# A change to a kernel

A Trainium2 kernel in raw Bass. Each change is traced through the code before it is run; then its result is given, and at the end why.

## The inputs

From the reference program:

~~~python
D_MODEL = 1024
BATCH = 1
SEQ = 512
DEPTH = 2
N_EVEN = (DEPTH + 1) // 2
N_ODD = DEPTH // 2
D_FF = 2816
POOL_WINDOWS = (2, 4, 8, 16)
POOL_GROUPS = len(POOL_WINDOWS)
POOL_DIM = D_MODEL // 2
POOL_GROUP_DIM = POOL_DIM // POOL_GROUPS
MLA_HEADS = 8
QK_NOPE_DIM = D_MODEL // 16
QK_ROPE_DIM = D_MODEL // 32
QK_HEAD_DIM = QK_NOPE_DIM + QK_ROPE_DIM
V_HEAD_DIM = D_MODEL // 16
Q_LORA_RANK = 3 * D_MODEL // 8
KV_LORA_RANK = D_MODEL // 4
ROPE_THETA = 10000.0
Q_BLOCK = 128
MIX_IN_EVEN = POOL_DIM + Q_LORA_RANK + KV_LORA_RANK + QK_ROPE_DIM
MIX_OUT_EVEN = POOL_DIM + MLA_HEADS * V_HEAD_DIM
CONV_DIM = D_MODEL
CONV_WIDTH = 3
NORM_EPS = 1e-6
DEPTH_2 = 1
MIX_WIDTH = D_MODEL
FNET_WIDTH = MIX_WIDTH // 2
FNET_GROUPS = 4
FNET_GROUP_DIM = FNET_WIDTH // FNET_GROUPS
HEAD_DIM = 64
N_Q_HEADS = (MIX_WIDTH - FNET_WIDTH) // HEAD_DIM
N_KV_HEADS = 2
GQA_GROUP = N_Q_HEADS // N_KV_HEADS
ATTN_WIDTH = N_Q_HEADS * HEAD_DIM
KV_WIDTH = N_KV_HEADS * HEAD_DIM
GRID_W = 64
def setup_inputs(seed=0):
    out = dict(first_inputs(seed))
    for name, value in second_inputs(seed + 1).items():
        if name != "x":
            out[name + "_2"] = value
    return out
def setup_inputs(seed=0):
    import zlib
    import numpy as np
    out = dict(_drawn_inputs(seed))
    spreads = {}
    factors = {'a_q_a_norm': 8.0,
     'a_kv_a_norm': 5.697,
     'a_q_head_norm': 8.0,
     'a_k_head_norm': 8.0,
     'ffn1_norm_2': 4.35,
     'mix_norm_2': 3.957,
     'fnet_b_2': 29.45,
     'q_norm_2': 8.0,
     'k_norm_2': 8.0,
     'ffn2_norm_2': 4.732}
    for name, (base, spread) in spreads.items():
        noise = np.random.default_rng([zlib.crc32(name.encode()), seed]).standard_normal(out[name].shape)
        drawn = base * np.exp(spread * noise) if base else spread * noise
        out[name] = __import__('jax').numpy.asarray(drawn.astype(out[name].dtype))
    for name, factor in factors.items():
        out[name] = (out[name] * factor).astype(out[name].dtype)
    return out
~~~

## The kernel

This version passes the check below. Parts that the changes do not touch are left out, as marked.

~~~python
from collections import namedtuple
from contextlib import ExitStack
import numpy as np
import concourse.bass as bass
from concourse import mybir
from concourse.alu_op_type import AluOpType as ALU
F = mybir.dt.float32
R = mybir.dt.float32r
ACT = mybir.ActivationFunctionType
AX = mybir.AxisListType.X
T = 512
D = 1024
KT = D // 128
EPS = 1e-6
CAP = 1024
N_RAW = 8
N_RING = 4
PLAIN = (0, 1, 2)
GROUPED = 2560
DOWN = ((0, 2, 4), (2, 4, 4), (4, 6, 4), (6, 7, 8), (7, 8, 8))
FIRST = ((0, 128), (128, 256), (256, 512), (512, 768), (768, 1024))
REST = ((0, 256), (256, 512), (512, 768), (768, 1024))
# ... lines 23 to 40 left out
    def up(self, *names):
        self.n += 1
        self.also(*names)
        return self.sem
# ... lines 45 to 50 left out
    def wait_ge(self, event, name):
        if name is HERE:
            value = event.n
        elif isinstance(name, int):
            value = name
        elif self.counting:
            value = event.value.get(name, 1)
        else:
            value = event.value[name]
        if value > self.seen.get(event, 0):
            self.seen[event] = value
            self.e.wait_ge(event.sem, value)
class Counting:
    def wait_ge(self, *a, **k):
        return self
    def then_inc(self, *a, **k):
        return self
# ... lines 68 to 73 left out
def chunks(w, k0, k1, n0, n1, per=None):
    n = n1 - n0
    per = per or min(4, CAP // n)
    got = []
    for k in range(k0, k1, per * 128):
        top = min(k1, k + per * 128)
        full, rest = divmod(top - k, 128)
        cut = k + full * 128
        assert rest in (0, 64)
# ... lines 83 to 89 left out
def chunks_rest(wg, wu, parts):
    f = wg.shape[1]
    n = f - GROUPED
    return [([(0, (0, n), 0, rows_of(wg, k0, k1, GROUPED, f)), (0, (n, 2 * n), 0, rows_of(wu, k0, k1, GROUPED, f))],
             2 * n, (k1 - k0) // 128) for k0, k1 in parts]
def chunks_ffn(s, wg, wu, wd):
    got = chunks_rest(wg, wu, FIRST if s == 1 else REST)
    for n0 in range(0, GROUPED, 512):
        blocks = {}
        for kh in range(2):
            for name, w, k0 in (("B11", wg, 0), ("B12", wu, 0), ("B21", wg, 512), ("B22", wu, 512)):
                k = k0 + 256 * kh
# ... lines 102 to 120 stand in the diff
        r = min(allowed, key=lambda slot: (ring.get(slot, -1), slot))
        units.append(Unit(width, nk, r, ring.get(r), ahead, source, total))
        ring[r] = len(units) - 1
# ... lines 124 to 130 stand in the diff
        if first and s in AFTER_MIXER:
# ... lines 132 to 157 stand in the diff
    got += chunks_ffn(1, a["ffn1_w_gate"][0], a["ffn1_w_up"][0], a["ffn1_w_down"][0])
    wi = a["a_w_in"][0]
    for n0, n1 in ((0, 256), (256, 512), (896, 1024), (1024, 1184), (512, 768), (768, 896)):
        got += chunks(wi, 0, D, n0, n1, 8 if n1 - n0 == 128 else 4)
    got += chunks(a["a_w_pool"][0].rearrange("g c d -> (g c) d"), 0, 512, 0, 128)
    for n0 in (0, 512):
        got += chunks(a["a_w_kv_up"][0], 0, 256, n0, n0 + 512)
    got += chunks(a["a_w_q_up"][0], 0, 384, 0, 288)
    got += chunks(a["a_w_out"][0], 0, 512, 0, 256)
    for n0, n1 in ((288, 576), (576, 768)):
        got += chunks(a["a_w_q_up"][0], 0, 384, n0, n1)
    for k0 in (0, 512):
        for n0 in range(256 if k0 == 0 else 0, D, 256):
# ... lines 171 to 174 left out
        for part in (1, 2, 0):
# ... lines 176 to 190 left out
def build(nc, a, out):
    ctx = ExitStack()
    with ctx:
        def sem(name):
            return ctx.enter_context(nc.semaphore(name))
# ... lines 196 to 201 left out
        mm, whi, act, wlo, dve, pool = (Event(sem(n)) for n in ("mm", "whi", "act", "wlo", "dve", "pool"))
        raw_in = [Event(sem(f"raw_in{i}")) for i in range(N_RAW)]
        par_in, gain_in, out_in = Event(sem("par_in")), Event(sem("gain_in")), Event(sem("out_in"))
        x_in = [Event(sem(f"x_in{t}")) for t in range(KT)]
        X = sb("X", [128, KT, T], F)
        Xh = sb("Xh", [128, KT, T], R)
        Xl = sb("Xl", [128, KT, T], R)
        raw = [sb(f"raw{i}", [128, CAP], F) for i in PLAIN]
# ... lines 210 to 227 left out
        small = [sb(f"small{i}", [128, 4], F) for i in range(2)]
        r4 = [sb(f"r4{i}", [128, 4], F) for i in range(2)]
        pairs = [ctx.enter_context(nc.psum_tensor(f"pair{i}", [128, 2, 512], F)) for i in range(4)]
        banks = [pairs[i // 2][:, i % 2, :] for i in range(8)]
# ... lines 232 to 238 left out
        loads, units, release, sums_before = plan(weight_stream(a))
# ... lines 240 to 244 left out
        Sf = [at(f"Sf{j}", [128, 4, 256], F, 4096 * j) for j in range(4)]
        Sh = [at(f"Sh{j}", [128, 4, 256], R, 45056 + 8192 * j) for j in range(4)]
        Sl = [at(f"Sl{j}", [128, 4, 256], R, 49152 + 8192 * j) for j in range(4)]
        part = [at(f"part{j}", [128, CAP], F, 77824 + 4096 * j) for j in range(2)]
# ... lines 249 to 255 left out
        U2 = nc.alloc_sbuf_tensor_at("U2", [128, 2, T], F, offset=rb_at)
        U3 = nc.alloc_sbuf_tensor_at("U3", [128, 2, T], F, offset=diag_at)
        def Hh(k):
            return Hh0[:, k, :] if k < 16 else Hh16[:, k - 16, :] if k < 20 else Hh20[:, k - 20, :]
# ... lines 260 to 348 left out
        def exp_args(m, k):
            if m.causal:
                return {"bias": m.nb[:, k:k + 1], "scale": asc[:, k % 4, k // 4:k // 4 + 1]}
            return {"bias": m.mx[:, k:k + 1]}
        bank_of = {}
        class BankRing:
            def __init__(self, free):
                self.free_banks = list(free)
            def take(self, name, among=range(8)):
                bank_of[name] = next((b for b in self.free_banks if b in among), self.free_banks[0])
                self.free_banks.remove(bank_of[name])
                return bank_of[name]
            def free(self, name):
                self.free_banks.append(bank_of[name])
# ... lines 363 to 370 stand in the diff
            name = {3: "ffn2_0", 4: "ffn1_1", 6: "ffn2_1", 7: "ffn1_2", 9: "ffn2_2"}.get(s)
            return col(name, k) if name else gain0[:, k:k + 1]
        def last_block(s):
            return FFN[s][0] - 128 * 21
        def tensor_program(e, w):
            mm.n = 0
            used = [0]
            held = {}
            def take(b, name):
                before, held[b] = held.get(b), name
                for event in (act, dve):
                    if ("read", before) in event.value:
                        w.wait_ge(event, ("read", before))
                return banks[b]
            def chunk():
                n = used[0]
                used[0] += 1
                w.wait_ge(whi, ("w", n))
                w.wait_ge(wlo, ("w", n))
# ... lines 390 to 402 left out
            def proj(outs, widths, kt, hi, lo, ready, hooks):
                into = [take(*o) for o in outs]
                k = 0
                while k < kt:
                    n, h, l, nk = chunk()
                    for kk in range(nk):
                        last = k + kk == kt - 1
# ... lines 410 to 420 left out
            def nothing():
# ... lines 422 to 434 left out
            def stats(s, ba=6, bb=7):
                def sums():
                    squares_summed(ba, ("stat", s), acc[(s - 1) % 2], ("sq", s - 1))
                def spread():
                    bank = take(bb, ("rb", s))
                    w.wait_ge(dve, ("diag", s))
                    w.wait_ge(act, "ones")
                    e.matmul(bank[:, :], onesR[:, :], diag[:, 0, :], start=True, stop=False)
                    e.matmul(bank[:, :], onesR[:, :], diag[:, 1, :], start=False, stop=True).then_inc(mm.up(("rb", s)), 1)
                return sums, spread
            def residual(s, tile_bank, hi, lo, kt, ready):
                for t0, t1, _ in DOWN:
                    proj([(tile_bank(t), ("down", s, t)) for t in range(t0, t1)], [128] * (t1 - t0), kt, hi, lo, ready, None)
            def last_tile(s, half):
                rows = []
                def sums(part):
# ... lines 451 to 463 left out
                for part, (q0, q1) in enumerate(HALVES):
                    name = ("down", s, 7, part)
                    bank = take(LAST[part][0], name)
                    for k in range(22):
                        if k == len(rows):
                            _, h, l, nk = chunk()
# ... lines 470 to 473 left out
                        else:
                            mm3(bank[:, q0:q1], h[:, kk, :], l[:, kk, :], Hh(k)[:, q0:q1], Hl[:, k, q0:q1], k == 0, k == 21,
                                *([name] if k == 21 else []))
                        if part == 1 and k == 6:
                            sums(0)
                        if part == 1 and k == 14:
                            factors(0)
                sums(1)
                factors(1)
            def take_pair(p, name):
                for b in (2 * p, 2 * p + 1):
                    take(b, name)
# ... lines 486 to 492 stand in the diff
                    e.transpose(bank[0:rows, 128 * t:128 * t + 128], H[:, k, t, 0:rows], ident).then_inc(
                        mm.up(("turn", s, k)), 1)
# ... lines 495 to 502 stand in the diff
                    for kk in range(nk):
                        last = k + kk == KT - 1
                        ready(k + kk)
                        for t in range(4):
                            sl = slice(128 * t, 128 * t + 128)
                            names = [("rest", s, t)] if last else []
                            if kk == nk - 1 and t == 3:
                                names.append(("used", u))
                            mm3(into[t][:, 0:2 * n], Xh[:, k + kk, sl], Xl[:, k + kk, sl], h[:, kk, :], l[:, kk, :],
                                k + kk == 0, last, *names)
                    k += nk
                    if hooks:
                        hooks.pop(0)()
            def product(s, g, into, name, lh, ll, kh0, column, start, between=None):
                for kh in range(2):
                    if kh and between:
                        between()
                    u, h, l, _ = chunk()
                    for kk in range(2):
                        k, end = kh0 + 2 * kh + kk, kh == 1 and kk == 1
                        for i in range(2):
                            sl = slice(column + 128 * i, column + 128 * i + 128)
                            names = [("used", u)] if kk and i else []
                            if end and i:
                                names.append((name, s, g))
                            mm3(into[:, i, :], lh[:, k, sl], ll[:, k, sl], h[:, kk, :], l[:, kk, :],
                                start and kh == 0 and kk == 0, end, *names, again=not start)
            def ffn(s):
                rest(s)
                def made(j):
                    w.wait_ge(act, ("Sh", s, j))
                    w.wait_ge(dve, ("Sl", s, j))
# ... lines 535 to 556 stand in the diff
                        for kk in range(nk):
                            if t0 == 0 and k + 2 < 22:
                                turn_hidden(s, k + 2)
                            w.wait_ge(act, ("hh", s, k))
                            w.wait_ge(dve, ("hl", s, k))
                            for i, bank in enumerate(into):
                                sl = slice(128 * i, 128 * i + 128)
                                names = [("down", s, t0 + i)] if k == 21 else []
                                if kk == nk - 1 and i == len(into) - 1:
                                    names.append(("used", u))
                                if k == 21 and half:
                                    mm2(bank[:, :], h[:, kk, sl], l[:, kk, sl], Hh(k), *names)
# ... lines 569 to 573 left out
            def token_major(b, name, srcs, h, l, width, n=None):
                bank = take(b, name)
                for k, (xh, xl) in enumerate(srcs):
                    last = k == len(srcs) - 1
                    mm3(bank[:, 0:width], xh, xl, h[:, k, 0:width], l[:, k, 0:width], k == 0, last,
                        *([name] if last else []), *([("used", n)] if last and n is not None else []))
            def turn(b, name, srcs, rows=128):
                bank = take(b, name)
                for t, src in enumerate(srcs):
                    e.transpose(bank[0:rows, t * 128:(t + 1) * 128], src, ident).then_inc(mm.up(name), 1)
            def first_half(s, t, ks=range(4)):
                if ks[0] == 0 and t % 2 == 0:
                    held["out"] = chunk()
                n, h, l, _ = held["out"]
# ... lines 588 to 596 left out
            def second_half(s, pair, ks):
                if ks[0] == 0:
                    held["pair", pair] = chunk()
                n, h, l, _ = held["pair", pair]
                into = []
# ... lines 602 to 616 left out
            def attention(m, prepare, fill):
                s = m.s
                free = ring[0].free
                def scores(k):
                    h, i = divmod(k, 4)
                    n, q = m.cols(k), slice(128 * (k % 4), 128 * (k % 4) + 128)
                    qh, ql, kh, kl = qk(m, h)
# ... lines 624 to 632 left out
                    else:
                        e.matmul(bank[:, :], qh[:, q], kl, start=True, stop=False)
                        e.matmul(bank[:, :], qh[:, q], kh, start=False, stop=True).then_inc(mm.up(("score", s, k)), 1)
                def output(h, part):
# ... lines 637 to 644 left out
                    for j in js:
# ... lines 646 to 649 left out
                        last = [("out", s, h), ("out", s, h, part)] if j == js[-1] else []
# ... lines 651 to 704 left out
            def mixer_mla(s):
                hooks = [nothing, *stats(s)]
# ... lines 707 to 793 left out
            def mixer_fnet(s):
                hooks = [nothing, *stats(s, 3, 4)]
                ready = x_ready(s)
                for blk, width in enumerate((256, 512)):
                    into = [4 * (1 - blk) + t for t in range(4)]
                    k0 = 0
                    while k0 < KT:
                        n, h, l, nk = chunk()
                        for t in range(4):
# ... lines 803 to 805 left out
                            for k in range(nk):
                                kk = k0 + k
                                ready(kk)
                                last = kk == KT - 1
# ... lines 810 to 818 left out
                n, h, l, _ = chunk()
                for g in range(4):
# ... lines 821 to 823 left out
                    for j in range(4):
                        sl, c = slice(128 * j, 128 * j + 128), slice(128 * (j // 2), 128 * (j // 2) + 128)
                        last = [("chan", s, g)] if j == 3 else []
# ... lines 827 to 845 left out
                def over_tokens(g):
# ... lines 847 to 849 left out
                    for j in range(4):
                        n, h, l, _ = over[j // 2]
# ... lines 852 to 862 left out
                def later():
                    over_tokens(3)
                    n, h, l, _ = chunk()
# ... lines 866 to 886 left out
        def scalar_program(e, w):
            act.n = whi.n = 0
            split, used, squares = [0], [0], [0]
            def high():
# ... lines 891 to 896 left out
                else:
                    i = units[n].source[1]
                    w.wait_ge(raw_in[loads[i].slot], ("w", i))
                if units[n].before is not None:
                    w.wait_ge(mm, ("used", units[n].before))
                e.activation(part_of(n, wh), source_of(n), ACT.Copy).then_inc(whi.up(("w", n)), 1)
            def use(chunks=1):
                for _ in range(chunks):
                    used[0] += 1
                    while split[0] < len(units) and split[0] - units[split[0]].ahead < used[0]:
                        high()
            def square(src, dst=None, scale=1.0, view=lambda b: b[:, :]):
                if dst is None:
# ... lines 910 to 913 left out
                    e.activation(view(sq[c % 2]), src, ACT.Square, scale=scale).then_inc(act.up(("square", c)), 1)
                else:
                    e.activation(dst, src, ACT.Square).then_inc(act.up(), 1)
            def x_square(s, t):
                if t == 0 and s >= 2:
                    w.wait_ge(mm, ("stat", s - 1))
                square(X[:, t, :], acc[s % 2][:, :] if t == 0 else None)
            def x_high(s, t, gain, *free):
# ... lines 922 to 924 left out
                e.activation(Xh[:, t, :], X[:, t, :], ACT.Copy, scale=col(gain, t)).then_inc(act.up(("xh", s, t)), 1)
            def copy(dst, src, *names, scale=1.0):
                e.activation(dst, src, ACT.Copy, scale=scale).then_inc(act.up(*names), 1)
# ... lines 928 to 934 left out
            def residual(s, kt, gain):
                for t0, t1, per in DOWN if s < 9 else DOWN[0:-1]:
                    if t0 > 0 or s == 5:
                        use(-(-kt // per))
                    for t in range(t0, t1):
                        if gain:
                            x_high(s, t, gain, "xused", s)
                        w.wait_ge(dve, ("x", s, t))
                        x_square(s, t)
            def hidden_high(s, k):
                rows = last_block(s) if k == 21 else 128
# ... lines 946 to 957 stand in the diff
                    w.wait_ge(dve, ("C21", s, g))
                    e.activation(U3[:, i, :], U3[:, i, :], ACT.Silu, scale=r4[s % 2][:, 2 + i:3 + i]).then_inc(
                        act.up(("silu", s, g, 2 + i)), 1)
            def ffn(s):
                f, gain = FFN[s]
                n = f - GROUPED
                use(2 if s == 1 else 1)
                if s > 1:
                    begin(s)
                for k in range(4):
                    if s > 1:
# ... lines 969 to 1000 stand in the diff
                            hidden_high(s, 0)
                            hidden_high(s, 1)
                if s == 1:
                    constants()
                for k in range(22):
# ... lines 1006 to 1011 left out
                residual(s, 22, gain)
            def attention(m, prepare, fill):
                s = m.s
                def exponentials(k):
                    n, P = m.cols(k), m.P[k % len(m.P)]
                    w.wait_ge(dve, ("nb", s, k))
                    if k >= len(m.P):
                        w.wait_ge(mm, ("turn", s, k - len(m.P)))
# ... lines 1020 to 1022 left out
                    e.activation(P[:, 0:n], banks[bank_of["score", s, k]][:, 0:n], ACT.Exp, **exp_args(m, k),
                                 accum_out=m.L[:, k:k + 1]).then_inc(act.up(("exp", s, k), ("read", ("score", s, k))), 1)
# ... lines 1025 to 1031 left out
                def turned_high(k):
                    w.wait_ge(mm, ("turn", s, k))
                    w.wait_ge(mm, ("out", s, k // 4 - 1, k % 4 // 2) if k >= 4 else ("ahead", s))
                    copy(turned(m, k)[0], banks[bank_of["turn", s, k]][:, 0:m.cols(k)].rearrange("p (c q) -> p c q", q=128),
                         ("turned", s, k))
                def put(h):
                    rows, g = m.q_rows(h), 4 + h // 2
# ... lines 1039 to 1077 left out
            def mixer_mla(s):
# ... lines 1079 to 1118 left out
                for c in range(2):
                    use()
                    for t in range(4):
# ... lines 1122 to 1125 left out
                        w.wait_ge(pool, ("r4", s, "kv"))
                        copy(aktm[:, t, hs, 0:64], v4[:, :, 0:64], ("knope", s, c, t), scale=r1)
                        square(v4[:, :, 0:64], None, r1, lambda b: b[:, 0:256].rearrange("p (h c) -> p h c", h=4))
                        copy(aVh[:, t, vs].rearrange("p (h c) -> p h c", h=4), v4[:, :, 64:128], ("v", s, t), ("vh", s, c, t),
                             scale=r1)
# ... lines 1131 to 1177 left out
            def mixer_fnet(s):
                begin(s)
                use(2)
                for blk in range(2):
# ... lines 1182 to 1185 left out
                    for t in range(4):
                        bank = banks[4 * (1 - blk) + t]
                        w.wait_ge(mm, ("tok", s, blk, t))
                        if blk == 0:
                            k2, v2 = (bank[:, o:o + 128].rearrange("p (h c) -> p h c", h=2) for o in (0, 128))
                            w.wait_ge(pool, ("r4", s))
# ... lines 1192 to 1272 left out
            for part, (q0, q1) in enumerate(HALVES):
                w.wait_ge(dve, ("x", 9, 7, part))
                e.activation(fsq[:, q0:q1], X[:, 7, q0:q1], ACT.Square).then_inc(act.up(("fsq", part)), 1)
        def vector_program(e, w):
            dve.n = wlo.n = 0
            split, used, sums = [0], [0], [0]
# ... lines 1279 to 1281 left out
            def add(n):
                a, b, op = units[n].sum
                for where, i in (a, b):
                    if where == "raw":
                        w.wait_ge(raw_in[loads[i].slot], ("w", i))
                w.wait_ge(dve, HERE)
                e.tensor_tensor(half_of(units[n].source), half_of(a), half_of(b), op).then_inc(dve.up(("t", n)), 1)
            def low():
# ... lines 1290 to 1295 left out
                w.wait_ge(whi, ("w", n))
                if units[n].before is not None:
                    w.wait_ge(mm, ("used", units[n].before))
                e.tensor_tensor(part_of(n, wl), source_of(n), part_of(n, wh).bitcast(F), ALU.subtract).then_inc(
                    wlo.up(("w", n)), 1)
            def use(chunks=1):
                for _ in range(chunks):
                    used[0] += 1
                    while split[0] < len(units) and split[0] - units[split[0]].ahead < used[0]:
                        low()
            def tt(dst, a, b, op, *names):
                e.tensor_tensor(dst, a, b, op).then_inc(dve.up(*names), 1)
            def stt(dst, a, scalar, b, op0, op1, *names):
                e.scalar_tensor_tensor(dst, a, scalar, b, op0, op1).then_inc(dve.up(*names), 1)
# ... lines 1310 to 1320 left out
            def reduce_square(dst, n, c0):
# ... lines 1322 to 1324 left out
                e.tensor_reduce(dst, sq[c % 2][:, 0:n].rearrange("p (h c) -> p h c", c=c0), AX, ALU.add).then_inc(
# ... lines 1326 to 1334 left out
            def add_to_x(s, t, bank, product, name):
                w.wait_ge(mm, product)
                tt(X[:, t, :], bank[:, :], X[:, t, :], ALU.add, name, ("read", product))
            def variance(dst, b, n, product, *names):
                w.wait_ge(mm, product)
                ts(dst[:, :], banks[b][:, 0:4], 1.0 / n, EPS, ALU.mult, ALU.add, ("read", product), *names)
            def norm(s, b=6):
                variance(small[s % 2], b, D, ("stat", s), ("var", s))
                w.wait_ge(pool, ("r4", s))
# ... lines 1344 to 1355 left out
            def residual(s, tile_bank, kt, factor, gain):
                for t0, t1, per in DOWN if s < 9 else DOWN[0:-1]:
                    if t0 > 0 or s == 5:
                        use(-(-kt // per))
                    for t in range(t0, t1):
                        w.wait_ge(mm, ("down", s, t))
                        stt(X[:, t, :], banks[tile_bank(t)][:, :], factor, X[:, t, :], ALU.mult, ALU.add, ("x", s, t),
                            ("read", ("down", s, t)))
                        if gain:
                            x_low(s, t, gain, "xused", s)
# ... lines 1366 to 1372 stand in the diff
            def gate(s, g, first):
                for i in range(2):
                    t = first + i
                    h = H[:, 4 * g:4 * g + 4, t, :]
                    a = (U2 if first == 0 else U3)[:, i, :].rearrange("p (k f) -> p k f", k=4)
# ... lines 1378 to 1386 stand in the diff
                    if n == 256:
                        stt(H[:, 20:22, t, :], bank[:, n:2 * n].rearrange("p (k f) -> p k f", k=2), r4[s % 2][:, t:t + 1],
                            a.rearrange("p (k f) -> p k f", k=2), ALU.mult, ALU.mult, *names)
                    else:
                        stt(H[:, 20, t, :], bank[:, n:n + 128], r4[s % 2][:, t:t + 1], a[:, 0:128], ALU.mult, ALU.mult)
                        stt(H[:, 21, t, 0:n - 128], bank[:, n + 128:2 * n], r4[s % 2][:, t:t + 1], a[:, 128:n], ALU.mult,
                            ALU.mult, *names)
            def hidden(g, first):
                return H[:, 4 * g:4 * g + 4, first:first + 2, :].rearrange("p k t f -> p t k f")
            def blocks(ap):
                return ap[:, :, :].rearrange("p t (k f) -> p t k f", k=4)
            def ffn(s):
                f, gain = FFN[s]
# ... lines 1400 to 1431 stand in the diff
                            gate(s, g - 1, 0)
# ... lines 1433 to 1454 stand in the diff
                            wlo.also(("grouped", s))
                            hidden_low(s, 0)
                            hidden_low(s, 1)
                for k in range(22):
                    if k % 4 == 0:
                        use()
                    if k + 2 < 22:
# ... lines 1462 to 1468 stand in the diff
                    w.wait_ge(mm, ("score", s, k))
                    e.tensor_reduce(m.mx[:, k:k + 1], banks[bank_of["score", s, k]][:, 0:m.cols(k)], AX, ALU.max, negate=True).then_inc(
                        dve.up(("nb", s, k)), 1)
                def invert(k):
                    w.wait_ge(act, ("exp", s, k))
                    e.reciprocal(m.Li[:, k:k + 1], m.L[:, k:k + 1]).then_inc(dve.up(("inv", s, k)), 1)
# ... lines 1475 to 1483 left out
                def put(h):
                    rows, g = m.q_rows(h), 4 + h // 2
# ... lines 1486 to 1509 left out
                for k in range(36):
                    last = m.causal and k + m.ahead == 31
# ... lines 1512 to 1540 left out
            def mixer_mla(s):
# ... lines 1542 to 1623 left out
                e.tensor_reduce(assr[:, :], akrs[:, :, :], AX, ALU.add).then_inc(dve.up(), 1)
# ... lines 1625 to 1667 left out
                w.wait_ge(pool, ("r4", s, "q"))
# ... lines 1669 to 1720 left out
            def mixer_conv(s):
                begin(s)
                r = rb[s % 2][:, :]
                for m in range(KT):
# ... lines 1725 to 1737 left out
                    w.wait_ge(mm, ("hh", s, m))
# ... lines 1739 to 1912 left out
            def last_add(part):
                q = slice(*HALVES[part])
                w.wait_ge(mm, ("down", 9, 7, part))
                stt(X[:, 7, q], banks[LAST[part][0]][:, q], 0.5, X[:, 7, q], ALU.mult, ALU.add, ("x", 9, 7, part))
            def last_norm(part):
                w.wait_ge(mm, ("stat", 10, part))
                ts(small[part][:, 0:2], banks[LAST[part][1]][:, 0:2], 1.0 / D, EPS, ALU.mult, ALU.add, ("var", 10, part))
                w.wait_ge(pool, ("r4", 10, part))
# ... lines 1921 to 1937 left out
        def gpsimd_program(e, w):
            pool.n = 0
            def tt(dst, a, b, op, *names):
                e.tensor_tensor(dst, a, b, op).then_inc(pool.up(*names), 1)
# ... lines 1942 to 2019 left out
            def mixer_fnet(s):
# ... lines 2021 to 2025 left out
                def rotate(dst, n, *names):
                    c = turns[0]
                    turns[0] += 1
                    A, B = (b[c % 2][:, 0:n * 64].rearrange("p (h c) -> p h c", c=64) for b in (gra, grb))
                    w.wait_ge(dve, ("rotate", s, c))
                    if len(dst.shape) == 4:
                        A, B = (bc(v, 2, [128, n, 2, 64]) for v in (A, B))
# ... lines 2033 to 2052 left out
            for s in range(1, 10):
                {2: mixer_mla, 5: mixer_conv, 8: mixer_fnet}.get(s, norm)(s)
                pool.also(("end", s))
            for part in range(2):
                inverse_root(r4[part][:, 0:2], small[part][:, 0:2], [2], ("r4", 10, part), ("var", 10, part))
        def sync_program(e, w):
            for event in (*raw_in, *x_in, par_in, gain_in, out_in):
                event.n = 0
# ... lines 2061 to 2072 stand in the diff
                for row, (c0, c1), k0, src in moves:
                    dst = raw[r][row:row + src.shape[0], 0:nk * width].rearrange("p (k n) -> p k n", n=width)
                    e.dma_start(dst[:, k0:k0 + src.shape[1], c0:c1], src).then_inc(raw_in[r].sem, 16)
                    raw_in[r].n += 16
                raw_in[r].also(("w", n))
            def load_x(t):
                e.dma_start(X[:, t, :], a["xT"][t * 128:(t + 1) * 128, :]).then_inc(x_in[t].sem, 16)
# ... lines 2080 to 2107 left out
        def _(e):
            sync_program(e, Waits(e, False))
        @block.tensor
        def _(e):
            tensor_program(e, Waits(e, False))
        @block.scalar
        def _(e):
            scalar_program(e, Waits(e, False))
        @block.vector
        def _(e):
            vector_program(e, Waits(e, False))
        @block.gpsimd
        def _(e):
# ... lines 2121 to 2152 left out
def kernel(**inputs):
# ... lines 2154 to 2159 left out
    def rows(v):
        return np.broadcast_to(v.reshape(1, -1), (128, v.size))
    one = np.ones(32, np.float32)
    small = dict(consts)
# ... lines 2164 to 2191 left out
~~~

## The check

Each version is built for the chip and then run in the instruction-level simulator with its race detector on. The run must end, and the outputs must be finite and agree with the reference within bounds. A version can fail by a data race, a semaphore race, a deadlock, NaN or inf, wrong values, a read of memory that it has not written, or a refusal by the build. The simulator fills memory that was never written with NaN and refuses most reads of bytes that still belong to an earlier tile.

## Change 1, to the kernel above

~~~diff
--- before.py
+++ after.py
@@ -102,19 +102,19 @@
                 blocks[name, kh] = ([(0, (0, 512), 0, rows_of(w, k, k + 256, n0, n0 + 512))], 512, 2)
         got.append((s, n0 == 0, blocks))
     return got + chunks_down(wd, wg.shape[1])
-LOADS = (("B22", 0), ("B12", 0), ("B22", 1), ("B12", 1), ("B11", 0), ("B11", 1), ("B21", 0), ("B21", 1))
-UNITS = ("t3", "B11", "t2", "t1", "t4", "B22", "B21")
-LAST_USE = {"B11": 6, "B12": 6, "B22": 10, "B21": 12}
-LEAD = 2
+LOADS = (("B11", 0), ("B12", 0), ("B11", 1), ("B12", 1), ("B22", 0), ("B22", 1), ("B21", 0), ("B21", 1))
+UNITS = ("B11", "t1", "t2", "t3", "t4", "B22", "B21")
+LAST_USE = {"B12": 2, "B11": 6, "B22": 10, "B21": 12}
 AFTER_MIXER = (3, 6, 9)
 def plan(stream):
     loads, units, release = [], [], []
     holder, ring = {}, {}
     free_at = {r: -1.0 for r in range(N_RAW)}
-    def load(chunk, allowed, until, last):
+    sums = {}
+    def load(chunk, allowed, last):
         r = min(allowed, key=lambda slot: (free_at[slot], slot))
         loads.append(Load(*chunk, r, holder.get(r)))
-        holder[r], free_at[r] = len(loads) - 1, until
+        holder[r], free_at[r] = len(loads) - 1, last
         release.append(last)
         return len(loads) - 1
     def unit(width, nk, allowed, ahead, source, total=None):
@@ -124,7 +124,7 @@
     for c in stream:
         u = len(units)
         if not isinstance(c[2], dict):
-            n = load(c, PLAIN, u + 0.5, ("low", u))
+            n = load(c, PLAIN if u >= len(FIRST) else range(N_RAW), u)
             unit(c[1], c[2], PLAIN, 2, ("raw", n))
             continue
         s, first, blocks = c
@@ -132,26 +132,21 @@
             for r in range(len(PLAIN), N_RAW):
                 holder[r], free_at[r] = ("end", s - 1), u - 4.0
         raw = {}
-        for name, kh in LOADS:
-            last = u + LAST_USE[name] + kh
-            if name == "B11":
-                raw[name, kh] = load(blocks[name, kh], range(N_RAW), last - LEAD, ("sum", last))
-            else:
-                raw[name, kh] = load(blocks[name, kh], range(N_RAW), last + 0.5, ("low", last))
+        start = first and s == 1
+        for name, kh in (sorted(LOADS, key=lambda part: UNITS.index(part[0]) if part[0] in UNITS[0:1] else LAST_USE[part[0]])
+                         if start else LOADS):
+            raw[name, kh] = load(blocks[name, kh], range(N_RAW), u + LAST_USE[name] + kh)
         for name in UNITS:
             for kh in range(2):
                 b11, b12, b21, b22 = (("raw", raw[b, kh]) for b in ("B11", "B12", "B21", "B22"))
                 part = ("part", kh)
                 source, total = {
-                    "t3": (part, (b22, b12, ALU.subtract)), "t2": (part, (part, b11, ALU.add)),
-                    "t1": (b12, (b12, b11, ALU.subtract)), "t4": (part, (b21, part, ALU.subtract)),
+                    "t1": (b12, (b12, b11, ALU.subtract)), "t2": (part, (b22, b12, ALU.subtract)),
+                    "t3": (b11, (part, b11, ALU.subtract)), "t4": (part, (b21, part, ALU.subtract)),
                     "B11": (b11, None), "B22": (b22, None), "B21": (b21, None)}[name]
+                if total:
+                    sums.setdefault(len(units) - (1 if start else 2), []).append(len(units))
                 unit(512, 2, range(N_RING), 3, source, total)
-    sums = {}
-    for n, got in enumerate(units):
-        if got.sum:
-            lead = LEAD if units[n - LEAD].ahead == 3 else 0
-            sums.setdefault(n - lead, []).append(n)
     return loads, units, release, sums
 def weight_stream(a):
     got = []
@@ -363,8 +358,19 @@
         HALVES = ((0, 256), (256, 512))
         LAST = ((3, 5, 7), (4, 6, 0))
         QGROUPS = ((0, 3), (3, 3), (6, 2))
-        PA, PB, PD, PE = 1, 0, 2, 3
-        TURNS = (0, 1, 6, 7)
+        ROLES = {3: (1, 0, 2, 3), 9: (3, 0, 1, 2)}
+        def pairs_of(s):
+            return ROLES.get(s, (1, 0, 3, 2))
+        def rest_bank(s, t):
+            _, b, d, _ = pairs_of(s)
+            return (2 * b, 2 * b + 1, 2 * d, 2 * d + 1)[t]
+        def turn_bank(s, k):
+            return rest_bank(s, k % 4)
+        def stat_bank(s):
+            return 2 * pairs_of(s)[0]
+        def down_bank(s, t):
+            a, b, d, e = pairs_of(s)
+            return 2 * (e, d, b, a)[t // 2] + t % 2
         FFN = {1: (2816, "mix_0"), 3: (2816, "ffn1_1"), 4: (2816, "mix_1"), 6: (2816, "ffn1_2"), 7: (2752, "mix_2"),
                9: (2752, None)}
         def gain_of(s, k):
@@ -486,7 +492,7 @@
                 return pairs[p]
             def turn_hidden(s, k):
                 rows = last_block(s) if k == 21 else 128
-                bank = take(TURNS[k % 4], ("turn", s, k))
+                bank = take(turn_bank(s, k), ("turn", s, k))
                 w.wait_ge(par_in, 16)
                 w.wait_ge(dve, ("h", s, k // 4))
                 for t in range(4):
@@ -495,8 +501,8 @@
             def rest(s):
                 n = FFN[s][0] - GROUPED
                 ready = x_ready(s)
-                hooks = [nothing] * (3 if s == 1 else 1) + [stats(s, 2)[0]]
-                into = [take(b, ("rest", s, t)) for t, b in enumerate((6, 7, 0, 1))]
+                hooks = [nothing] * (3 if s == 1 else 1) + [stats(s, stat_bank(s))[0]]
+                into = [take(rest_bank(s, t), ("rest", s, t)) for t in range(4)]
                 k = 0
                 while k < KT:
                     u, h, l, nk = chunk()
@@ -535,22 +541,23 @@
                 def first_turns():
                     turn_hidden(s, 0)
                     turn_hidden(s, 1)
+                a, b, d, x = pairs_of(s)
                 for g in range(5):
+                    product(s, g, take_pair(a, ("A", s, g)), "A", Xh, Xl, 0, 0, True)
+                    made(2)
+                    product(s, g, take_pair(x, ("E", s, g)), "E", Sh[2], Sl[2], 0, 0, True)
+                    made(1)
+                    product(s, g, take_pair(b, ("B", s, g)), "B", Sh[1], Sl[1], 0, 0, True)
                     made(0)
-                    product(s, g, take_pair(PD, ("D", s, g)), "D", Sh[0], Sl[0], 0, 0, True)
-                    product(s, g, take_pair(PA, ("A", s, g)), "A", Xh, Xl, 0, 0, True)
-                    made(1)
-                    product(s, g, take_pair(PB, ("B", s, g)), "B", Sh[1], Sl[1], 0, 0, True)
-                    made(2)
-                    product(s, g, take_pair(PE, ("E", s, g)), "E", Sh[2], Sl[2], 0, 0, True)
-                    product(s, g, take_pair(PB, ("B2", s, g)), "B2", Xh, Xl, 4, 256, True)
+                    product(s, g, take_pair(d, ("D", s, g)), "D", Sh[0], Sl[0], 0, 0, True)
+                    product(s, g, take_pair(b, ("B2", s, g)), "B2", Xh, Xl, 4, 256, True)
                     made(3)
-                    product(s, g, take_pair(PE, ("E2", s, g)), "E2", Sh[3], Sl[3], 0, 0, False)
-                    product(s, g, take_pair(PA, ("A2", s, g)), "A2", Xh, Xl, 4, 0, False, first_turns if g == 4 else None)
+                    product(s, g, take_pair(x, ("E2", s, g)), "E2", Sh[3], Sl[3], 0, 0, False)
+                    product(s, g, take_pair(a, ("A2", s, g)), "A2", Xh, Xl, 4, 0, False, first_turns if g == 4 else None)
                 mm.also(("xused", s))
                 half = last_block(s) < 128
                 for t0, t1, _ in DOWN if s < 9 else DOWN[0:-1]:
-                    into = [take((4 + t) % 8, ("down", s, t)) for t in range(t0, t1)]
+                    into = [take(down_bank(s, t), ("down", s, t)) for t in range(t0, t1)]
                     k = 0
                     while k < 22:
                         u, h, l, nk = chunk()
@@ -946,12 +953,12 @@
                 w.wait_ge(mm, ("turn", s, k))
                 if 16 <= k < 20:
                     w.wait_ge(wlo, ("grouped", s))
-                copy(Hh(k)[0:rows, :], banks[TURNS[k % 4]][0:rows, :], ("hh", s, k))
+                copy(Hh(k)[0:rows, :], banks[turn_bank(s, k)][0:rows, :], ("hh", s, k))
             def silu_early(s, g):
                 for i in range(2):
                     w.wait_ge(mm, ("A2", s, g))
                     w.wait_ge(dve, ("C12", s, g))
-                    e.activation(U2[:, i, :], pairs[PA][:, i, :], ACT.Silu, scale=r4[s % 2][:, i:i + 1]).then_inc(
+                    e.activation(U2[:, i, :], pairs[pairs_of(s)[0]][:, i, :], ACT.Silu, scale=r4[s % 2][:, i:i + 1]).then_inc(
                         act.up(("silu", s, g, i), ("read", ("A2", s, g))), 1)
             def silu_late(s, g):
                 for i in range(2):
@@ -969,32 +976,34 @@
                         w.wait_ge(dve, ("x", s - 1, 4 + k))
                     copy(Sf[2][:, k, :], X[:, 4 + k, 256:512], ("half2", s, k), scale=gain_of(s, 4 + k))
                 use()
-                for k in range(4):
-                    w.wait_ge(dve, ("S3", s))
-                    copy(Sh[0][:, k, :], Sf[0][:, k, :], ("Sh", s, 0), scale=gain_of(s, k))
+                w.wait_ge(dve, ("S1", s))
+                copy(Sh[2][:, :, :], Sf[2][:, :, :], ("Sh", s, 2))
                 use()
                 w.wait_ge(dve, ("N2", s))
                 copy(Sh[1][:, :, :], Sf[1][:, :, :], ("Sh", s, 1))
                 use()
-                for t in range(4):
-                    w.wait_ge(mm, ("rest", s, t))
-                    w.wait_ge(pool, ("r4", s))
-                    e.activation(U2[:, t // 2, 256 * (t % 2):256 * (t % 2) + n], banks[(6, 7, 0, 1)[t]][:, 0:n], ACT.Silu,
-                                 scale=r4[s % 2][:, t:t + 1]).then_inc(act.up(("rest", s, t)), 1)
-                w.wait_ge(dve, ("S1", s))
-                copy(Sh[2][:, :, :], Sf[2][:, :, :], ("Sh", s, 2))
                 for g in range(5):
                     for u in range(14):
                         use()
                         if u == 0 and g > 0:
                             silu_early(s, g - 1)
-                        if u == 1 and g == 0:
+                        if u == 0 and g == 0:
+                            for t in range(4):
+                                w.wait_ge(mm, ("rest", s, t))
+                                w.wait_ge(pool, ("r4", s))
+                                e.activation(U2[:, t // 2, 256 * (t % 2):256 * (t % 2) + n], banks[rest_bank(s, t)][:, 0:n],
+                                             ACT.Silu, scale=r4[s % 2][:, t:t + 1]).then_inc(act.up(("rest", s, t)), 1)
+                        if u == 2 and g == 0:
+                            for k in range(4):
+                                w.wait_ge(dve, ("S3", s))
+                                copy(Sh[0][:, k, :], Sf[0][:, k, :], ("Sh", s, 0), scale=gain_of(s, k))
+                        if u == 3:
+                            w.wait_ge(mm, ("A", s, g))
+                            w.wait_ge(dve, ("gated", s, g))
+                            copy(U2[:, :, :], pairs[pairs_of(s)[0]][:, :, :], ("U1", s, g), ("read", ("A", s, g)))
+                        if u == 5 and g == 0:
                             w.wait_ge(dve, ("S4", s))
                             copy(Sh[3][:, :, :], Sf[3][:, :, :], ("Sh", s, 3))
-                        if u == 4:
-                            w.wait_ge(mm, ("A", s, g))
-                            w.wait_ge(dve, ("gated", s, g))
-                            copy(U2[:, :, :], pairs[PA][:, :, :], ("U1", s, g), ("read", ("A", s, g)))
                         if u == 10:
                             silu_late(s, g)
                         if u == 13 and g == 4:
@@ -1366,7 +1375,7 @@
                         x_square(s, t)
             def hidden_low(s, k):
                 rows = last_block(s) if k == 21 else 128
-                bank = banks[TURNS[k % 4]]
+                bank = banks[turn_bank(s, k)]
                 dst = Hl[:, k, :] if rows == 128 else Hh(k)[rows:2 * rows, :]
                 w.wait_ge(act, ("hh", s, k))
                 tt(dst, bank[0:rows, :], Hh(k)[0:rows, :].bitcast(F), ALU.subtract, ("hl", s, k), ("read", ("turn", s, k)))
@@ -1378,9 +1387,9 @@
                     w.wait_ge(act, ("silu", s, g, t))
                     w.wait_ge(dve, (("C12" if first == 0 else "C22"), s, g))
                     stt(h, h, r4[s % 2][:, t:t + 1], a, ALU.mult, ALU.mult, *([("h", s, g), ("gated", s, g + 1)] if first == 0 else []))
-            def gate_rest(s, n):
-                for t in range(4):
-                    bank = banks[(6, 7, 0, 1)[t]]
+            def gate_rest(s, n, tokens):
+                for t in tokens:
+                    bank = banks[rest_bank(s, t)]
                     a = U2[:, t // 2, 256 * (t % 2):256 * (t % 2) + n]
                     names = [("read", ("rest", s, t)), ("h", s, 5), ("gated", s, 0)]
                     w.wait_ge(act, ("rest", s, t))
@@ -1400,32 +1409,21 @@
                 if s > 1:
                     begin(s)
                 use(2 if s == 1 else 1)
-                tt(Sf[0][:, :, :], X[:, 0:4, 0:256], X[:, 0:4, 256:512], ALU.subtract, ("S3", s))
                 for k in range(4):
                     w.wait_ge(act, ("half2", s, k))
                     stt(Sf[2][:, k, :], X[:, k, 256:512], gain_of(s, k), Sf[2][:, k, :], ALU.mult, ALU.add, ("S1", s))
                 use()
-                for k in range(4):
-                    w.wait_ge(act, ("Sh", s, 0))
-                    stt(Sl[0][:, k, :], Sf[0][:, k, :], gain_of(s, k), Sh[0][:, k, :].bitcast(F), ALU.mult, ALU.subtract,
-                        ("Sl", s, 0))
+                w.wait_ge(act, ("Sh", s, 2))
+                tt(Sl[2][:, :, :], Sf[2][:, :, :], Sh[2][:, :, :].bitcast(F), ALU.subtract, ("Sl", s, 2))
                 w.wait_ge(dve, ("S1", s))
                 for k in range(4):
                     stt(Sf[1][:, k, :], X[:, k, 0:256], gain_of(s, k), Sf[2][:, k, :], ALU.mult, ALU.subtract, ("N2", s))
-                variance(small[s % 2], 2, D, ("stat", s), ("var", s))
+                variance(small[s % 2], stat_bank(s), D, ("stat", s), ("var", s))
                 use()
                 w.wait_ge(act, ("Sh", s, 1))
                 tt(Sl[1][:, :, :], Sf[1][:, :, :], Sh[1][:, :, :].bitcast(F), ALU.subtract, ("Sl", s, 1))
-                w.wait_ge(dve, ("N2", s))
-                for k in range(4):
-                    stt(Sf[3][:, k, :], X[:, 4 + k, 0:256], gain_of(s, 4 + k), Sf[1][:, k, :], ALU.mult, ALU.add, ("S4", s))
-                use()
-                w.wait_ge(act, ("Sh", s, 2))
-                tt(Sl[2][:, :, :], Sf[2][:, :, :], Sh[2][:, :, :].bitcast(F), ALU.subtract, ("Sl", s, 2))
-                w.wait_ge(pool, ("r4", s))
-                gate_rest(s, f - GROUPED)
-                w.wait_ge(act, ("Sh", s, 3))
-                tt(Sl[3][:, :, :], Sf[3][:, :, :], Sh[3][:, :, :].bitcast(F), ALU.subtract, ("Sl", s, 3))
+                use()
+                a, b, d, x = (pairs[p] for p in pairs_of(s))
                 for g in range(5):
                     for u in range(14):
                         if u == 1 and g > 0:
@@ -1433,22 +1431,38 @@
                         if u == 6:
                             w.wait_ge(act, ("U1", s, g))
                             w.wait_ge(mm, ("B", s, g))
-                            tt(U2[:, :, :], U2[:, :, :], pairs[PB][:, :, :], ALU.subtract, ("U2", s, g), ("read", ("B", s, g)))
-                        if u == 7:
+                            tt(U2[:, :, :], U2[:, :, :], b[:, :, :], ALU.subtract, ("U2", s, g), ("read", ("B", s, g)))
+                        if u == 8:
                             w.wait_ge(mm, ("D", s, g))
                             w.wait_ge(dve, ("U2", s, g))
-                            tt(U3[:, :, :], pairs[PD][:, :, :], U2[:, :, :], ALU.add, ("U3", s, g), ("read", ("D", s, g)))
-                        if u == 8:
+                            tt(U3[:, :, :], d[:, :, :], U2[:, :, :], ALU.add, ("U3", s, g), ("read", ("D", s, g)))
                             w.wait_ge(mm, ("E", s, g))
                             w.wait_ge(dve, ("U3", s, g))
-                            tt(hidden(g, 2), blocks(pairs[PE]), blocks(U3), ALU.add, ("C22", s, g), ("read", ("E", s, g)))
+                            tt(hidden(g, 2), blocks(x), blocks(U3), ALU.add, ("C22", s, g), ("read", ("E", s, g)))
                         if u == 10:
                             w.wait_ge(mm, ("B2", s, g))
-                            tt(U3[:, :, :], pairs[PB][:, :, :], U3[:, :, :], ALU.add, ("C21", s, g), ("read", ("B2", s, g)))
+                            tt(U3[:, :, :], b[:, :, :], U3[:, :, :], ALU.add, ("C21", s, g), ("read", ("B2", s, g)))
                         if u == 12:
                             w.wait_ge(mm, ("E2", s, g))
-                            tt(hidden(g, 0), blocks(pairs[PE]), blocks(U2), ALU.add, ("C12", s, g), ("read", ("E2", s, g)))
+                            tt(hidden(g, 0), blocks(x), blocks(U2), ALU.add, ("C12", s, g), ("read", ("E2", s, g)))
                         use()
+                        if u == 0 and g == 0:
+                            gate_rest(s, f - GROUPED, (0, 1, 2, 3))
+                        if u == 1 and g == 0:
+                            tt(Sf[0][:, :, :], X[:, 0:4, 0:256], X[:, 0:4, 256:512], ALU.subtract, ("S3", s))
+                        if u == 2 and g == 0:
+                            for k in range(4):
+                                w.wait_ge(act, ("Sh", s, 0))
+                                stt(Sl[0][:, k, :], Sf[0][:, k, :], gain_of(s, k), Sh[0][:, k, :].bitcast(F), ALU.mult,
+                                    ALU.subtract, ("Sl", s, 0))
+                        if u == 3 and g == 0:
+                            w.wait_ge(dve, ("N2", s))
+                            for k in range(4):
+                                stt(Sf[3][:, k, :], X[:, 4 + k, 0:256], gain_of(s, 4 + k), Sf[1][:, k, :], ALU.mult, ALU.add,
+                                    ("S4", s))
+                        if u == 5 and g == 0:
+                            w.wait_ge(act, ("Sh", s, 3))
+                            tt(Sl[3][:, :, :], Sf[3][:, :, :], Sh[3][:, :, :].bitcast(F), ALU.subtract, ("Sl", s, 3))
                         if u == 11:
                             gate(s, g, 2)
                         if u == 13 and g == 4:
@@ -1462,7 +1476,7 @@
                         hidden_low(s, k + 2)
                     if k == 1:
                         gate(s, 4, 0)
-                residual(s, lambda t: (4 + t) % 8, 22, 0.5, gain)
+                residual(s, lambda t: down_bank(s, t), 22, 0.5, gain)
             def attention(m, prepare, fill, scales):
                 s = m.s
                 def largest(k):
@@ -2061,12 +2075,8 @@
             def fetch(n):
                 moves, width, nk, r, before = loads[n]
                 if isinstance(before, int):
-                    kind, u = release[before]
-                    if kind == "low":
-                        w.wait_ge(whi, ("w", u))
-                        w.wait_ge(wlo, ("w", u))
-                    else:
-                        w.wait_ge(dve, ("t", u))
+                    w.wait_ge(whi, ("w", release[before]))
+                    w.wait_ge(wlo, ("w", release[before]))
                 elif before:
                     for event in (mm, act, dve, pool):
                         w.wait_ge(event, before)
~~~

### Trace

1. Hunks in order.
 - `LOADS`, `UNITS`, `LAST_USE`: new order of weight blocks, with the sums t1 and t3 formed in place in the raw slots.
 - `load`: one number is now both `free_at` and the release unit. Chunks with `u < len(FIRST)` may take any of 8 slots.
 - Block loop of `plan`: sums are keyed one unit early at the start (`first and s == 1`) and two units early elsewhere.
 - `pairs_of`, `rest_bank`, `turn_bank`, `stat_bank`, `down_bank`: PSUM pairs per layer.
 - Tensor `rest`, `turn_hidden`, `ffn`: product order A, E, B, D, B2, E2, A2.
 - Scalar: order of `Sh`, the `rest` Silu, and the `U1` copy at u 3.
 - Vector: `gate_rest`, S3, Sl0, S4 and Sl3 move into g 0; U3 and C22 both fall at u 8.
 - Sync `fetch`: for an integer `before` it now always waits `whi` and `wlo` of `release[before]`.

2. Algebra of the units. t1 writes `b12 = b12 - b11`. t2 writes `part = b22 - b12`, which is B22-B12+B11. t3 writes `b11 = part - b11`, which is B22-B12. t4 writes `part = b21 - part`. These equal the old four sums, so the values agree. The PE now takes plain B11 first with Xh; E takes t1 with Sh[2]; B takes t2 with Sh[1]; D takes t3 with Sh[0]. Each unit stays with its old partner.

3. In-place overwrites. Does t3's sum overwrite B11 while unit 0 is still split? With lead 2, add(u+6) is issued before low(u+4), after low(u+0), which waited on `whi` of that unit. Likewise add(u+8) overwrites `part` before low(u+6), after low(u+4), which reads t2. `add` also carries `w.wait_ge(dve, HERE)`, so earlier sums have landed.

4. PSUM. For s=1 the roles are a=1, b=0, d=3, x=2. Rest banks are 0, 1, 6, 7, the statistic is in bank 2, and the down banks run 4,5,6,7,0,1,2,3. For s=9 (3,0,1,2): rest 0,1,2,3, statistic 6, down 4,5,2,3,0,1,6. For s=3 (1,0,2,3): rest 0,1,4,5, statistic 2, down 6,7,4,5,0,1,2,3. In every case the pairs are disjoint, and `take` waits for the last named reader of a bank. Scalar and vector use the same functions, so the banks match.

5. Moved waits. `gate_rest` lost the direct `pool ("r4", s)` wait, but `w.wait_ge(act, ("rest", s, t))` follows the scalar's own wait on that event. Scalar's `U1` copy still waits `("gated", s, g)`, so U2 is not overwritten under `gate_rest`. C22 at u 8 waits D, U3 and E; the PE issues E before D, and neither needs that step. S4 waits `N2`; Sl3 waits `Sh 3`. S3 is issued by vector after `use` at u 1, and scalar asks for it at u 2; the PE reaches `made(0)` only for unit 6. No cycle appears there.

6. Release of B12. Its slot is read by t1 (sum and both splits) and also by t2's sum, `"t2": (part, (b22, b12, ALU.subtract))`. The release is `u + 2 + kh`, the t1 split. Is t2's sum issued before that split? In the ordinary case the key is `len(units) - 2`: unit u+4+kh is keyed to u+2+kh. The name `sums_before`, and the old lead of 0, which put a sum in front of its own split, say that the add runs before `low` of the key. So add(u+4) precedes low(u+2) on the vector queue, exactly in time. This case closes.

7. Start case. The key is `len(units) - 1`. FIRST gives five plain units 0 to 4, so the first block has u = 5. Units are B11 5,6; t1 7,8; t2 9,10; t3 11,12. The keys are add(7) at 6, add(8) at 7, add(9) at 8, add(10) at 9. The vector order is therefore add(8), low(7), add(9), low(8), add(10), low(9). B12 kh 0 is released at unit 7, yet add(9), which reads it, follows low(7). B12 kh 1 is released at unit 8, yet add(10) follows low(8). The one-unit lead does not match a release tuned for two.

8. Does any load reuse that slot early? FIRST takes slots 0 to 4 with `free_at` 0 to 4. The start sort gives B11, B12, B22, B21: B11 to slots 5, 6; B12 to 7, 0; B22 to 1, 2; B21 to 3, 4. Then `free_at` is 11, 12 for slots 5, 6; 7 for slot 7; 8 for slot 0; 15 to 18 for slots 1 to 4. At the next block u = 19, and the first load (B11, kh 0) takes the smallest, slot 7. Its `before` is load 7, and `release[7]` is 7. The next load (B12, kh 0) takes slot 0 with release 8. Both reuse a B12 slot at once.

9. Do other waits order that fetch after add(9)? `fetch(13)` waits only `whi ("w", 7)` and `wlo ("w", 7)`. The fetches ahead of it, loads 8 to 12, wait on units 0 to 4. wlo 7 is incremented by low(7), before add(9) is issued. add(9) itself waits `raw_in` of B22 in slot 1, load 9, so it can even be held back while the Sync queue goes on. Nothing on Sync waits on `dve ("t", 9)`. The DMA writing slot 7 and the vector read of slot 7 are therefore unordered. Lines 1290 to 1295 and part of the sync program are left out; the printed waits give no edge. The Trainium skill's architecture page states that engines run in parallel and synchronize only through semaphores, so queue position on Vector gives Sync no protection.

10. Cycle check for the later blocks. In steady state the next block's B11 0 and B12 0 wait on units 2 and 3 of the previous block, and add(u) is needed before low(u-2), previous unit 12. The kh 1 pair waits on 6 and 7, needed before 13. B22 waits on 10 and 11. No sum waits for a load whose release lies behind it.

11. Weighing. Algebra, banks and moved waits close. The fault is the first FFN block: t2's sum reads B12 after the unit that frees its slot, and two loads of the next block go to those slots. The missing order does not depend on the schedule, so the race detector should report it; wrong values are only possible, if the DMA lands early. The forecast is a data race in SBUF on raw slots 7 and 0.

Verdict before the run: it fails with a data race (chance of passing: 10 in 100).

### Result

The version failed with a data race.

~~~text
RaceCondition: Single-core race (core 0)
WRITE(raw7_104) without proper synchronization with prior op READ(raw7_104) which is DVE instruction #37, but this WRITE is only synchronized with DVE instructions through #36. The current op is SDMA packets on HWDGE queue of SP (qSPDynamicHW) engines 0,1,2,3,4,5,6,7,8,9,10,11,12,13,14,15 (#28 on engine 0).
Prior Instruction I-19614 : DVE TensorTensor wait:S[dve]>=28 out=[dt.float32@part0_96_set:[[1024, 128], [1, 1024]]] in=[dt.float32@raw1_53_set:[[1024, 128], [1, 1024]], dt.float32@raw7_104_set:[[1024, 128], [1, 1024]]] op=AluOpType.subtract  update:S[dve]++1
Current Instruction I-247 :  SP DMACopy wait:S[wlo]>=8 out=[dt.float32@raw7_104_set:[[1024, 128], [512, 2], [1, 512]]] in=[dt.float32@in_ffn1_w_gate_set+512:[[2816, 128], [360448, 2], [1, 512]]] queue=qSPDynamicHW mode=Copy oob_is_err=True cce_op=AluOpType.bypass single_packet=False ant_dge_precooked=True  update:S[raw_in7]+=16
~~~

## Trying a fix

Steps 7 to 9 found it. DVE #37, `raw1_53_set` minus `raw7_104_set` into `part0_96_set`, is add(9). I-247 refills slot 7 after `S[wlo]>=8`, which is low(7), #36. Slot 0 has the same gap behind add(10). With lead one, B12 must be released one unit later.

~~~diff
--- before.py
+++ after.py
@@ -136,5 +136,5 @@
         for name, kh in (sorted(LOADS, key=lambda part: UNITS.index(part[0]) if part[0] in UNITS[0:1] else LAST_USE[part[0]])
                          if start else LOADS):
-            raw[name, kh] = load(blocks[name, kh], range(N_RAW), u + LAST_USE[name] + kh)
+            raw[name, kh] = load(blocks[name, kh], range(N_RAW), u + LAST_USE[name] + kh + (start and name == "B12"))
         for name in UNITS:
             for kh in range(2):
~~~

The releases become units 8 and 9, whose `low` calls follow add(9) and add(10), so the refills of slots 7 and 0 are ordered. `free_at` becomes 8 and 9, still below 11, so the slot choice stays. These sums need only B22 loads 9 and 10, fetched earlier, so no cycle appears. Later blocks keep their lead of two and their release. The remaining risk is a second fault hidden behind this early one. Chance of passing: 77 in 100.

The patched version passed the check.

The run confirms that releases 8 and 9 order both refills; the patched version was not run on a chip. It cures the fault, and those two refills, loads 13 and 14 of the second block, become eligible one unit later. "need only B22 loads 9 and 10" is false: `(part, (b22, b12, ALU.subtract))` also reads B12, loads 7 and 8, likewise fetched earlier. "must be released" is too strong: keying the sums two units early would also order them.

## Why change 1 failed

A slot may be refilled only behind its last reader. The Trainium skill's architecture page says engines synchronize only through semaphores. Before the change, `"B12": 6` released B12 at its t1 unit, after both sums that read it. On a chip the DMA could overwrite the slot, which by then holds t1, before the subtract of t2 reads it: a real harm (not run).

The trace in hindsight. The trace's forecast was right, and steps 7 to 9 decided it. The result settles the order of sum and split, which had leaned on left-out lines 1290 to 1295 and, in step 6, on an inference from `sums_before` and the old lead.

Step 10 is false: "add(u) is needed before low(u-2), previous unit 12". Unit u is plain B11 and has no sum; the first sum is u+2, keyed to u, so it falls before low(u), previous unit 14. Its "needed before 13" is likewise wrong: the kh 1 sum u+3 is keyed to u+1, previous unit 15. The conclusion of no cycle is unaffected.

The second race, on slot 0, is not in the message; the patched version covers it too, with release 9.

To carry over. When a change alters how early a derived operand is computed, or which unit releases a buffer, recheck every release that is tied to another instruction's position: the waits of the refill must still order it after the last reader, in the special first block as well as in the steady one.
